# A change to a kernel

A Trainium2 kernel in raw Bass. Each change is traced through the code before it is run; then its result is given, and at the end why.

## The inputs

From the reference program:

~~~python
D_MODEL = 1024
BATCH = 1
SEQ = 1024
DEPTH = 1
DEC_BATCH = 1
DEC_SEQ = 32
PAST_LEN = 1024
CHUNK = 64
SSM_WIDTH = D_MODEL // 2
SSM_GROUP_CH = 16
SSM_GROUPS = SSM_WIDTH // SSM_GROUP_CH
SSM_STATE = 64
POOL_WIDTH = D_MODEL // 2
POOL_WINDOWS = (2, 4, 8, 16)
POOL_GROUPS = len(POOL_WINDOWS)
POOL_GROUP_CH = POOL_WIDTH // POOL_GROUPS
POOL_OUT_CH = D_MODEL // POOL_GROUPS
POOL_HIST = max(POOL_WINDOWS) - 1
IN_WIDTH = SSM_WIDTH + POOL_WIDTH + 2 * D_MODEL
D_FF = -(-8 * D_MODEL // (3 * 256)) * 256
RMS_EPS = 1e-6
A_RE_MAX = -1e-4
kernel_name = "s5_pool_gated_hybrid_stream_step"
~~~

The reference program's inputs, by name, type and shape:

~~~text
x_prompt: float32 [1, 1024, 1024]
x_sample: float32 [1, 32, 1024]
state_ssm_re: float32 [1, 1, 32, 64]
state_ssm_im: float32 [1, 1, 32, 64]
state_pool: float32 [1, 1, 15, 512]
g_mix: float32 [1, 1024]
w_in: float32 [1, 1024, 3072]
ssm_a_re: float32 [1, 32, 64]
ssm_a_im: float32 [1, 32, 64]
ssm_log_dt: float32 [1, 32]
ssm_b_re: float32 [1, 32, 64, 16]
ssm_b_im: float32 [1, 32, 64, 16]
ssm_c_re: float32 [1, 32, 16, 64]
ssm_c_im: float32 [1, 32, 16, 64]
ssm_d: float32 [1, 32, 16]
w_glu_a: float32 [1, 512, 1024]
w_glu_b: float32 [1, 512, 1024]
pool_w: float32 [1, 4, 128, 256]
pool_scale: float32 [1, 1024]
w_out: float32 [1, 1024, 1024]
g_ffn: float32 [1, 1024]
w_ffn_gate: float32 [1, 1024, 2816]
w_ffn_up: float32 [1, 1024, 2816]
w_ffn_down: float32 [1, 2816, 1024]
g_final: float32 [1024]
~~~

## The kernel

This version passes the check below. Parts that the changes do not touch are left out, as marked.

~~~python
from contextlib import ExitStack
import numpy as np
import concourse.bass as bass
from concourse import mybir
from concourse.alu_op_type import AluOpType as ALU
F32 = mybir.dt.float32
F32R = mybir.dt.float32r
I32 = mybir.dt.int32
ACT = mybir.ActivationFunctionType
ds = bass.ds
P = 128
D = 1024
SEQ, DEC = 1024, 32
T = SEQ + DEC
KD = D // P
BLK = T // 3
TT = -(-T // P)
W_SSM = W_POOL = D // 2
KS = W_SSM // P
G, H, NS = 32, 16, 64
PAIRS = G // 2
L = 8
NC = T // L
NCP = SEQ // L
NCG = NC + 1
SLOTS = NCG + 1
SEG, STEPS = 8, NCP // 8
WINDOWS = (2, 4, 8, 16)
HIST = 15
FF = 2816
FCH = FF // P // 2
EPS = 1e-6
# ... lines 33 to 38 stand in the diff
MAGIC = 12582912.0
S_GATE, T_GATE = 4, 4
S_POOL, T_POOL = 12, 12
# ... lines 42 to 45 left out
S_TAIL, T_TAIL = 102, 168
T_LAST = T_TAIL + 4
CHUNKS = ((0, 384), (384, 384), (768, 288))
def hybrid_layer(nc, t_in, t_out):
    ctx = ExitStack()
    with ctx:
        def sb(name, shape, dt=F32, stack=ctx):
            return stack.enter_context(nc.sbuf_tensor(name, shape, dt))
        def overlay(*tensors):
            with ExitStack() as stack:
                return [sb(n, s, d, stack) for n, s, d in tensors]
# ... lines 57 to 59 left out
        ones = sb("ones", [P, P])
        inv_count = sb("inv_count", [P, 4, 16])
        gains = sb("gains", [P, 4, KD])
# ... lines 63 to 65 left out
        rstd_row = sb("rstd_row", [P, T])
        ss = sb("ss", [P, 4, TT])
# ... lines 68 to 73 left out
        zeros = sb("zeros", [P, 16])
# ... lines 75 to 79 left out
        U, S, TO, CA, W, UT, pl_hi, pl_lo, gate_t = overlay(
# ... lines 81 to 89 left out
        _, WT = overlay(("pad1", [P, G * NCG], F32), ("WT", [P, 2, PAIRS, P], F32))
        q_space = G * NCG + 2 * PAIRS * SLOTS
        _, tmp_a, _, tmp_b = overlay(("pad2", [P, q_space], F32), ("tmp_a", [P, PAIRS * 9 * H], F32),
# ... lines 93 to 95 left out
        w_at = q_space + G * P + 2 * PAIRS * 9 * H
        _, x_t = overlay(("pad17", [P, w_at], F32), ("x_t", [P, XT_SLOTS, D], F32))
        diag, rstd_u = overlay(("diag", [P, TT, P], F32), ("rstd_u", [P, L, NCG], F32))
        _, gate0 = overlay(("pad24", [P, q_space + PAIRS * 9 * H], F32), ("gate0", [P, T], F32))
        _, gate1 = overlay(("pad25", [P, w_at + PAIRS * 9 * H], F32), ("gate1", [P, T], F32))
        _, gate_s = overlay(("pad26", [P, ut_at], F32), ("gate_s", [P, 2, T], F32))
        _, UP, sum_a, sum_b = overlay(("pad5", [P, ut_at], F32), ("UP", [P, T + 2 * HIST], F32),
                                      ("sum_a", [P, T + 2 * HIST], F32), ("sum_b", [P, T + 2 * HIST], F32))
        pl_at = ut_at + KS * L * NCG
        _, b_raw, prm, CT, BD = overlay(
            ("pad6", [P, pl_at], F32), ("b_raw", [P, 2, PAIRS, H], F32), ("prm", [P, 3, PAIRS], F32),
            ("CT", [P, 2, PAIRS, H], F32), ("BD", [P, 2, PAIRS, 2 * H], F32))
        _, BB, PW, pt, skip_k, K_sb = overlay(
            ("pad18", [P, pl_at + 2 * T], F32), ("BB", [P, 2, PAIRS, H], F32), ("PW", [P, 2, L + 1, PAIRS], F32),
            ("pt", [P, 30, PAIRS], F32), ("skip_k", [2 * H, PAIRS * H], F32), ("K_sb", [2 * H, PAIRS, P], F32))
        _, CA_st = overlay(("pad7", [P, w_at], F32), ("CA_st", [P, G, P], F32))
        _, S_st = overlay(("pad19", [P, w_at - 2 * PAIRS * 9 * H], F32), ("S_st", [P, G, NCG], F32))
        n_fill = 6 * (SEG - 1) * (STEPS - 1)
# ... lines 114 to 121 stand in the diff
                                   ("sig_s", [P, 2, T], F32))
        hT, _, hg_hi, hg_lo, sq, sq_sum = overlay(
            ("hT", [P, KD, T], F32), ("pad14", [P, q_space - KD * T], F32),
            ("hg_hi", [P, KD, T], F32R), ("hg_lo", [P, KD, T], F32R), ("sq", [P, 2, T], F32), ("sq_sum", [P, T], F32))
        sq_five = sq[:, :, :].rearrange("p a t -> p (a t)")[:, 0:5 * 384].rearrange("p (j c) -> p j c", j=5)
        base.close()
        f_hi, f_lo, f_g, f_s, f_u, f_h = overlay(
            ("f_hi", [P, 2, T], F32R), ("f_lo", [P, 2, T], F32R), ("f_g", [P, T], F32), ("f_s", [P, T], F32),
            ("f_u", [P, T], F32), ("f_h", [P, T], F32))
# ... lines 131 to 136 stand in the diff
        A3, B3 = bank_a[:, :, 0:BLK], bank_b[:, :, 0:BLK]
        def gate_at(n):
            return (gate0, gate1)[n][:, :] if n < 2 else gate_s[:, n % 2, :]
        def at_tile(buf, n):
            return buf[:, n, :] if isinstance(n, int) else buf[:, ds(n, 1), :].rearrange("p a t -> p (a t)")
        def last_bank(i):
            c = CHUNKS[i // KD][1]
            return (bank_a if i % 6 < 3 else bank_b)[:, i % 3, 0:c]
        def chunk(buf, i):
            c0, c = CHUNKS[i // KD]
            return buf[:, i % KD, c0:c0 + c]
        def sq_slot(i):
            b, n = i // KD, i % KD
            j = n - 3 if n > 5 else (5 * b + n - 1) % 3
            return sq_five[:, j, 0:CHUNKS[b][1]]
        def sq_adds(b):
            return KD - 1 + 5 * b
# ... lines 154 to 159 left out
        x_in = [sem(f"x_in{i}") for i in range(TT)]
        stage_in = [sem("stage_in0"), sem("stage_in1")]
        hi_ready, lo_ready = sem("hi_ready"), sem("lo_ready")
        tile_done, evac_done = sem("tile_done"), sem("evac_done")
        ones_ready, dve_step = sem("ones_ready"), sem("dve_step")
        x_squared, x_hi_ready, x_lo_ready = sem("x_squared"), sem("x_hi_ready"), sem("x_lo_ready")
        ms_ready, root_ready, diag_ready, row_ready, row_used = (
            sem("ms_ready"), sem("root_ready"), sem("diag_ready"), sem("row_ready"), sem("row_used"))
# ... lines 168 to 171 left out
        to_zero, k_ready, to_in = sem("to_zero"), sem("k_ready"), sem("to_in")
        ut_out, u_in = sem("ut_out"), sem("u_in")
# ... lines 174 to 179 left out
        y_out_dram, yt_in = sem("y_out_dram"), [sem(f"yt_in{n}") for n in range(KS)]
        y_sq, y_arg, y_sig, y_val, y_hi_ready, y_lo_ready = (
            sem("y_sq"), sem("y_arg"), sem("y_sig"), sem("y_val"), sem("y_hi_ready"), sem("y_lo_ready"))
# ... lines 183 to 185 left out
        ss_turned, hg_hi_ready, hg_lo_ready, sq_ready, sq_used = (
            sem("ss_turned"), sem("hg_hi_ready"), sem("hg_lo_ready"), sem("sq_ready"), sem("sq_used"))
        fs_ready, fh_ready, f_hi_ready, f_lo_ready = (
            sem("fs_ready"), sem("fh_ready"), sem("f_hi_ready"), sem("f_lo_ready"))
        y_scaled, y_stored = sem("y_scaled"), sem("y_stored")
# ... lines 191 to 206 left out
        def tok(tt):
            return min(P, T - tt * P)
        def slab3(slot):
            return stage[:, slot, :].rearrange("p (k n) -> p k n", n=P)
        def spill_mp(sp, g):
            for r in range(2):
                n = 2 * g + r
                sp.wait_ge(evac_done, T_POOL + 5 * g + 4 + r)
# ... lines 215 to 217 left out
        def _(sp):
            def slab(s, slot, pieces):
                if not (isinstance(s, int) and s < 2):
                    sp.wait_ge(lo_ready, s - 1)
                for i, (dst, src) in enumerate(pieces):
                    sp.dma_start(dst, src).then_inc(stage_in[slot], 16)
            def load_xs(k):
                sp.dma_start(xs[:, k, :], xT[k * P:(k + 1) * P, :]).then_inc(xs_in[k], 16)
            def load_x(tt):
                src = x_p[tt * P:(tt + 1) * P, :] if tt < SEQ // P else x_s
                if tt >= XT_SLOTS:
                    sp.wait_ge(x_squared, tt - XT_SLOTS + 1)
                sp.dma_start(x_t[0:tok(tt), tt % XT_SLOTS, :], src).then_inc(x_in[tt], 16)
            sp.dma_start(gains[:], t_in["p_gains"]).then_inc(gains_in, 16)
# ... lines 232 to 252 left out
            for tt in range(XT_SLOTS, TT):
                load_x(tt)
            def gate_slab(n):
                c0 = 2 * W_SSM + n * P
                slab(S_GATE + n, n % 2, [(slab3(n % 2), w_in[:, :, c0:c0 + P])])
            def spill_gate(n):
                sp.wait_ge(gs_sig, n + 1)
                sp.dma_start(gate_dram[n * P:(n + 1) * P, :], gate_at(n)).then_inc(gate_out[n % 2], 16)
            for n in range(4):
# ... lines 262 to 284 stand in the diff
                slab(S_POOL + 4 * g + i, i % 2, [(slab3(i % 2), w_in[:, :, c0:c0 + P])])
            def pool_w_slab(g):
                slab(S_POOL + 4 * g + 3, 1, [(stage[:, 1, 0:2 * P], pool_w[g])])
# ... lines 288 to 291 left out
            for g in range(4):
# ... lines 293 to 304 left out
                if g == 2:
# ... lines 306 to 309 left out
                    sp.wait_ge(y_out_dram, 16 * L)
                    for n in range(KS):
                        sp.dma_start(YT[:, n], y_dram[n * P:(n + 1) * P]).then_inc(yt_in[n], 16)
# ... lines 313 to 329 left out
            for n in range(KD):
                slab(S_OUT + n, n % 2, [(slab3(n % 2), w_o[:, :, n * P:(n + 1) * P])])
                if n == 1:
                    sp.wait_ge(tile_done, T_OUT)
                    for k in range(KD):
                        sp.dma_start(hT[:, k, :], xT[k * P:(k + 1) * P, :]).then_inc(xt_in[k], 16)
# ... lines 336 to 361 left out
        def _(pe):
            def tile(t, banks, slot, terms, hi, lo, ready=None, halfway=None):
                if not (isinstance(t, int) and t < 2):
                    pe.wait_ge(evac_done, t - 1)
                for i, (col, k) in enumerate(terms):
# ... lines 367 to 370 left out
                    for b in range(3):
                        for step, (w, x) in enumerate(((w_hi, hi), (w_hi, lo), (w_lo, hi))):
                            mm = pe.matmul(banks[:, b, 0:BLK], w[:, slot, col:col + P],
# ... lines 374 to 377 left out
            def rstd_rows(n, scaled, tail):
                pe.wait_ge(diag_ready, n)
                for tt in range(TT):
                    out = aux[:, tt // 4, (tt % 4) * P:(tt % 4 + 1) * P] if tt < 8 else tail
                    mm = pe.matmul(out, ones[0:tok(tt), :], scaled[0:tok(tt), tt, 0:tok(tt)], start=True, stop=True)
                mm.then_inc(row_ready, 1)
            def pair_pass(k, n, w, x, first, last):
                banks = bank_b if n else bank_a
                for b in range(3):
                    mm = pe.matmul(banks[:, b, 0:BLK], w[:, n, k * P:(k + 1) * P], x[:, k, b * BLK:(b + 1) * BLK],
# ... lines 388 to 400 left out
            for n in range(2):
                pe.wait_ge(lo_ready, n + 1)
                for k in range(KD):
                    mm = pair_pass(k, n, w_lo, x_hi, False, k == KD - 1)
# ... lines 405 to 410 left out
            def turn_k():
                pe.wait_ge(ca_ready, 1)
                pe.wait_ge(row_used, 1)
                for q in range(4):
                    if q >= 2:
                        pe.wait_ge(k_evac, q - 1)
                    for i in range(4):
                        for comp in range(2):
                            mm = pe.matmul(aux[0:2 * H, q % 2, i * P:(i + 1) * P], BD[:, comp, 4 * q + i, :],
                                           CA[:, comp, 4 * q + i, 0:P], start=(comp == 0), stop=(comp == 1))
                    mm.then_inc(k_turn, 1)
            def turn_w():
                pe.wait_ge(wt_ready, 1)
                pe.wait_ge(k_evac, 4)
                for r in range(8):
                    if r >= 2:
                        pe.wait_ge(w_evac, r - 1)
                    for i in range(4):
                        mm = pe.transpose(aux[:, r % 2, i * P:(i + 1) * P], WT[:, r // 4, 4 * (r % 4) + i, :], ident[:, :])
                    mm.then_inc(w_turn, 1)
# ... lines 431 to 444 left out
            def turn_v():
                pe.wait_ge(u_in, 16 * L)
                pe.wait_ge(w_evac, 8)
                for pr in range(PAIRS):
                    if pr >= 2:
                        pe.wait_ge(v_evac, pr - 1)
                    for comp in range(2):
                        for g2 in range(2):
                            mm = pe.matmul(aux[64 * g2:64 * g2 + 64, (pr + 1) % 2, comp * NCG:(comp + 1) * NCG],
                                           W[:, comp, pr, 64 * g2:64 * g2 + 64], U[:, 2 * pr + g2, :], start=True, stop=True)
                    mm.then_inc(v_turn, 1)
            def turn_y():
# ... lines 457 to 459 left out
                pe.wait_ge(to_in, 32 * L)
                for r in range(12):
                    g2, prs = r % 2, range(3 * (r // 2), min(3 * (r // 2) + 3, PAIRS))
                    if r >= 2:
                        pe.wait_ge(y_evac, r - 1)
                    for i, pr in enumerate(prs):
                        out = aux[:, g2, i * NCG:(i + 1) * NCG]
                        pe.matmul(out, TO[:, 2 * pr + g2, :], U[:, 2 * pr + g2, :], start=True, stop=False)
                        mm = pe.matmul(out, CA_st[:, 2 * pr + g2, :], S_st[:, 2 * pr + g2, :], start=False, stop=True)
                    mm.then_inc(y_turn, 1)
            for n in range(KD):
                pe.wait_ge(lo_ready, S_GATE + 1 + n)
# ... lines 472 to 482 stand in the diff
                if g == 1:
                    turn_y()
            pe.wait_ge(y_lo_ready, KS)
            with pe.Fori(0, 4) as m:
                for r in range(2):
                    pe.wait_ge(lo_ready, 2 * m + (S_GLU + 1 + r))
                    tile(4 * m + (T_GLU + 2 * r), bank_a, r, [(k * P, k) for k in range(KS)], y_hi, y_lo)
                    tile(4 * m + (T_GLU + 2 * r + 1), bank_b, r, [((KS + k) * P, k) for k in range(KS)], y_hi, y_lo)
            def sum_squares(n):
                pe.wait_ge(sq_used, (KD - 1) * n)
                pe.matmul(aux[:, 0, 0:TT], ones[:, :], zeros[:, 0:TT], start=True, stop=False, skip_group_check=True)
                for tt in range(TT):
                    mm = pe.matmul(aux[0:tok(tt), 0, tt:tt + 1], sq_sum[:, tt * P:tt * P + tok(tt)], ones[:, 0:1],
                                   start=False, stop=False, skip_group_check=True)
                mm.then_inc(ss_turned, 1)
# ... lines 498 to 533 left out
            def last_down(i, f):
                (c0, c), n, out = CHUNKS[i // KD], i % KD, last_bank(i)
                hi, lo = (f2_hi, f2_lo) if f else (f_hi, f_lo)
                wh, wl = (w_hi, w_lo) if f else (w2_hi, w2_lo)
                for r in range(2):
                    col = r * 4 * P + (n % 4) * P
                    for step, (w, x) in enumerate(((wh, hi), (wh, lo), (wl, hi))):
                        mm = pe.matmul(out, w[:, n // 4, col:col + P], x[:, r, c0:c0 + c],
                                       start=(f == 0 and r == 0 and step == 0), stop=(f == 1 and r == 1 and step == 2))
# ... lines 543 to 554 stand in the diff
                    pe.wait_ge(lo_ready, S_TAIL + 5 + i // 4)
                pe.wait_ge(evac_done, T_TAIL + 3 + i // 3)
                last_down(i, 0)
            pe.wait_ge(f_lo_ready, 2 * FCH)
            for i in range(3 * KD):
                if i >= 6:
                    pe.wait_ge(evac_done, T_LAST + i - 5)
                    last_down(i, 0)
                if i in (0, 4):
                    pe.wait_ge(lo_ready, S_TAIL + 7 + i // 4)
# ... lines 565 to 571 stand in the diff
                act.wait_ge(stage_in[slot], landed)
                if done is not None:
                    act.wait_ge(tile_done, done)
                act.activation(to[:, slot, 0:cols], stage[:, slot, 0:cols], ACT.Copy).then_inc(hi_ready, 1)
            def landed(s):
                return 16 * (s // 2 + 1) + (64 if s >= S_OUT else 16 * ((s - S_GLU) // 2 + 1) if s >= S_GLU else 0)
            def half(s, h):
                act.wait_ge((second_in if h else stage_in)[s], 16)
                cols = slice(h * SLAB // 2, (h + 1) * SLAB // 2)
                act.activation(w_hi[:, s, cols], stage[:, s, cols], ACT.Copy).then_inc(hi_ready if h else first_half, 1)
            def take_hi(k):
                act.wait_ge(xs_in[k], 16)
                act.activation(x_hi[:, k, :], xs[:, k, :], ACT.Copy, scale=gains[:, 0, k:k + 1]).then_inc(x_hi_ready, 1)
            def square(tt):
                act.wait_ge(x_in[tt], 16)
                row = x_t[0:tok(tt), tt % XT_SLOTS, :]
                act.activation(row, row, ACT.Square, accum_out=ss[0:tok(tt), 0, tt:tt + 1]).then_inc(x_squared, 1)
            def raw_u(n):
# ... lines 590 to 596 left out
                ins.then_inc(evac_done, 1)
# ... lines 598 to 621 left out
            def root(n):
                act.wait_ge(ms_ready, n)
                act.activation(ss[:, 1, :], ss[:, 0, :], ACT.Sqrt).then_inc(root_ready, 1)
            split(4, 0, landed(4), 3)
            raw_u(2)
            root(1)
            split(5, 1, landed(5), 4)
            act.wait_ge(row_ready, 1)
            raw_u(3)
            def gate(n):
                act.wait_ge(evac_done, T_GATE + n + 1)
                act.activation(gate_at(n), gate_at(n), ACT.Sigmoid).then_inc(gs_sig, 1)
            def split_gate(n):
                split(S_GATE + n, n % 2, landed(S_GATE + n), T_GATE + n - 1)
# ... lines 636 to 654 stand in the diff
                    act.activation(W[:, r // 4, 4 * (r % 4):4 * (r % 4) + 4, :],
                                   aux[:, r % 2, :].rearrange("p (i c) -> p i c", i=4), ACT.Copy).then_inc(w_evac, 1)
            def sigmoid_p(g, r):
                act.wait_ge(evac_done, 5 * g + T_POOL + 2 + r)
# ... lines 659 to 676 stand in the diff
                    act.wait_ge(s_ready, comp + 1)
                    for g2 in range(2):
                        act.activation(S_st[64 * comp:64 * comp + 64, g2:G:2, :], S[64 * g2:64 * g2 + 64, comp, :, 0:NCG],
                                       ACT.Copy).then_inc(s_stacked, 1)
                act.activation(out_state.rearrange("p s c q -> p c q s"), S[:, :, :, NCP:NCG + 1:NCG - NCP],
                               ACT.Copy).then_inc(st_evac, 1)
            def take_y():
                for r in range(12):
                    g2, n = r % 2, min(3, PAIRS - 3 * (r // 2))
# ... lines 686 to 700 stand in the diff
                split(n + (S_GLU + 2), r, count, None)
                act.wait_ge(merged_ready, n + 1)
                act.activation(at_tile(x_hi, n), at_tile(merged, n), ACT.Copy).then_inc(m_hi_ready, 1)
# ... lines 704 to 727 stand in the diff
            for n in (6, 7):
                glu(n, n % 2, landed(S_OUT + n - 6))
            def squares(n, i0, src):
                if n >= 3:
                    act.wait_ge(sq_used, i0 + n - 2)
                act.activation(sq[:, n % 2, :] if n else sq_sum[:, :], src, ACT.Square).then_inc(sq_ready, 1)
            for n in range(KD):
                split(S_OUT + n + 2, n % 2, landed(S_OUT + n + 2), T_OUT + n + 1)
                act.wait_ge(evac_done, T_OUT + n + 1)
                act.activation(hg_hi[:, n, :], hT[:, n, :], ACT.Copy, scale=gains[:, 1, n:n + 1]).then_inc(hg_hi_ready, 1)
                squares(n, 0, hT[:, n, :])
            def sig_f(t_gate):
                act.wait_ge(evac_done, t_gate + 1)
                act.activation(f_s[:, :], f_g[:, :], ACT.Sigmoid).then_inc(fs_ready, 1)
            def hi_f(r, count, to=f_hi):
                act.wait_ge(fh_ready, count)
                act.activation(to[:, r, :], f_h[:, :], ACT.Copy).then_inc(f_hi_ready, 1)
# ... lines 745 to 753 left out
            with act.Fori(1, FCH - 1) as c:
# ... lines 755 to 764 left out
                split(s0 + 7, 1, l0 + 48, t0 + 12)
                hi_f(1, 2 * c + 2)
            split(S_TAIL + 2, 0, landed(S_TAIL + 2), T_TAIL + 1)
            sig_f(T_TAIL)
            split(S_TAIL + 3, 1, landed(S_TAIL + 3), T_TAIL + 2)
            hi_f(0, 2 * FCH - 1, f2_hi)
            split(S_TAIL + 4, 0, landed(S_TAIL + 4), None, to=w2_hi)
            sig_f(T_TAIL + 2)
            split(S_TAIL + 5, 1, landed(S_TAIL + 5), None, to=w2_hi)
            split(S_TAIL + 6, 0, landed(S_TAIL + 6), T_TAIL + 3)
# ... lines 775 to 785 stand in the diff
                        act.wait_ge(ss_turned, 1 + b)
# ... lines 787 to 793 stand in the diff
        def _(pool):
            def lo(s, slot, cols=SLAB, hi=w_hi, to=w_lo):
                pool.wait_ge(hi_ready, s + 1)
                pool.tensor_tensor(to[:, slot, 0:cols], stage[:, slot, 0:cols], hi[:, slot, 0:cols],
# ... lines 798 to 802 left out
            pool.memset(TO[:, :, :], 0.0).then_inc(to_zero, 1)
# ... lines 804 to 808 left out
            for n in range(KD):
                lo(S_OUT + n + 2, n % 2)
                if n:
                    pool.wait_ge(sq_ready, n + 1)
                    if n >= 2:
                        pool.wait_ge(sq_used, n - 1)
                    pool.tensor_tensor(sq_sum[:, :], sq_sum[:, :], sq[:, n % 2, :], ALU.add).then_inc(sq_used, 1)
# ... lines 816 to 822 left out
            for b, (c0, c) in enumerate(CHUNKS):
                for n in range(1, 6):
                    pool.wait_ge(sq_ready, KD * (b + 1) + n + 1)
                    pool.wait_ge(sq_used, sq_adds(b) + n - 1)
                    pool.tensor_tensor(sq_sum[:, c0:c0 + c], sq_sum[:, c0:c0 + c], sq_slot(KD * b + n),
                                       ALU.add).then_inc(sq_used, 1)
        @block.vector
        def _(dve):
            steps = [0]
            def then(ins):
                steps[0] += 1
                ins.then_inc(dve_step, 1)
                dve.wait_ge(dve_step, steps[0])
            def tt_(out, a, b, op):
                return dve.tensor_tensor(out, a, b, op)
            MUL, ADD, SUB = ALU.mult, ALU.add, ALU.subtract
            dve.memset(zeros[:, :], 0.0)
            dve.memset(ss[:, :, :], 1.0)
            dve.memset(ones[:, :], 1.0).then_inc(ones_ready, 1)
            dve.wait_ge(gains_in, 16)
            for k in range(KD):
                dve.wait_ge(xs_in[k], 16)
# ... lines 845 to 852 stand in the diff
                then(tt_(ss[:, 3, c], ss[:, 2, c], ss[:, 2, c], MUL))
                then(tt_(ss[:, 3, c], ss[:, 3, c], ss[:, 0, c], MUL))
                then(dve.tensor_scalar(ss[:, 3, c], ss[:, 3, c], -0.5, 1.5, MUL, ADD))
                then(tt_(ss[:, 2, c], ss[:, 2, c], ss[:, 3, c], MUL))
                tt_(scaled[:, :, :], ident[:, :].unsqueeze(1).to_broadcast([P, w, P]),
                    ss[:, 2, c].unsqueeze(2).to_broadcast([P, w, P]), MUL).then_inc(diag_ready, 1)
            def take_rows(n, tail):
                dve.wait_ge(row_ready, n)
                dve.tensor_copy(rstd_row[:, 0:SEQ], aux[:, :, :].rearrange("p b c -> p (b c)"))
                if n == 1:
                    dve.wait_ge(evac_done, 4)
                dve.tensor_copy(rstd_row[:, SEQ:T], tail[:, 2, 384:384 + DEC]).then_inc(row_used, 1)
# ... lines 865 to 886 left out
            def scale_u(n):
                dve.wait_ge(evac_done, n + 1)
# ... lines 889 to 947 left out
            def scale_all_u():
# ... lines 949 to 955 left out
                dve.wait_ge(u_scaled, KS)
            def gate(n):
                dve.wait_ge(tile_done, T_GATE + n + 1)
                if n >= 2:
                    dve.wait_ge(gate_out[n % 2], 16 * (n // 2))
                tt_(b3(gate_at(n)), bank3(T_GATE + n), b3(rstd_row[:, :]), MUL).then_inc(evac_done, 1)
            def bank3(t):
                return B3 if t % 2 else A3
            def take_pool(g):
# ... lines 965 to 978 left out
                tt_(UP[:, 2 * HIST + SEQ:], banks[:, 2, BLK - DEC:BLK], rstd_row[:, SEQ:], MUL).then_inc(evac_done, 1)
                dve.wait_ge(evac_done, t0 + 1)
                src, dst = UP, sum_a
                for k in range(g + 1):
# ... lines 983 to 985 left out
                    src, dst = dst, (sum_b if dst is sum_a else sum_a)
# ... lines 987 to 990 left out
                tt_(dst[:, 0:16], head[:, :], UP[:, HIST:HIST + 16], SUB).then_inc(pooled_ready, 1)
                dve.wait_ge(pooled_hi, g + 1)
                tt_(pl_lo[:, :], dst[:, 0:T], pl_hi[:, :], SUB).then_inc(pooled_lo, 1)
            big = [P, PAIRS, L + 1, H]
# ... lines 995 to 998 left out
            ca = [CA[:, c].rearrange("p q (k h) -> p q k h", h=H) for c in range(2)]
            tt_(big_of(tmp_a), ct[0], pw[0], MUL)
# ... lines 1001 to 1006 stand in the diff
                                     SUB).then_inc(ca_ready, 1)
            mid = [P, PAIRS, L, H]
            def mid_of(t):
                return t[:, 0:PAIRS * L * H].rearrange("p (q k h) -> p q k h", q=PAIRS, h=H)
# ... lines 1011 to 1025 stand in the diff
            skip = skip_k[:, :].rearrange("h (q c) -> h q c", q=PAIRS)
# ... lines 1027 to 1034 stand in the diff
            then(dve.tensor_scalar(neg_a[:, 1, :], a8pow[:, 1, STEPS - 1, :], -1.0, None, MUL))
            gate(3)
            def mark(ins):
# ... lines 1038 to 1063 left out
            def scan_ends(s0, s1):
                for s in range(s0, s1):
                    advance(both[:, :, :, s, STEPS - 1], both[:, :, :, s - 1, STEPS - 1], STEPS - 1)
# ... lines 1067 to 1069 left out
            def scan_fill(c):
                for q0, w in ((0, 6), (6, 5), (11, 5)):
# ... lines 1072 to 1081 left out
                    then(tt_(sc_a[:, 0:n], sc_a[:, 0:n], sc_b[:, 0:n], SUB if c == 0 else ADD))
                    if q0 == 11:
                        tt_(dst, dst, u1, ADD).then_inc(s_ready, 1)
                        dve.wait_ge(s_ready, c + 1)
                    else:
                        then(tt_(dst, dst, u1, ADD))
            def scan_start():
                dve.wait_ge(v_evac, PAIRS)
# ... lines 1090 to 1121 stand in the diff
                if g:
                    dve.wait_ge(mp_out[r], 16 * g)
                tt_(b3(gate_t[:, r, :]), bank3(t), b3(rstd_row[:, :]), MUL).then_inc(evac_done, 1)
            def pool_last(g, r):
                t = 5 * g + T_POOL + 3 + r
                dve.wait_ge(gp_sig, 2 * g + r + 1)
                dve.wait_ge(tile_done, t + 1)
                dve.scalar_tensor_tensor(b3(gate_t[:, r, :]), bank3(t), gains[:, 3, 2 * g + r:2 * g + r + 1],
                                         b3(gate_t[:, r, :]), MUL, MUL).then_inc(evac_done, 1)
            for g in range(4):
# ... lines 1132 to 1149 stand in the diff
                    dve.wait_ge(merged_ready, n)
                dve.wait_ge(gate_in[r], m * 16 + 16)
                tt_(b3(glu_a[:, :]), A3, b3(sig_s[:, r, :]), MUL).then_inc(evac_done, 1)
                dve.wait_ge(evac_done, n * 2 + (T_GLU + 1))
                dve.wait_ge(b_sig, n + 1)
                tt_(glu_a[:, :], glu_a[:, :], glu_b[:, :], MUL).then_inc(evac_done, 1)
                dve.wait_ge(evac_done, n * 2 + (T_GLU + 2))
                dve.wait_ge(mp_in[r], m * 16 + 16)
                tt_(at_tile(merged, n), glu_a[:, :], pool_t[:, r, :], ADD).then_inc(merged_ready, 1)
                dve.wait_ge(m_hi_ready, n + 1)
                tt_(at_tile(x_lo, n), at_tile(merged, n), at_tile(x_hi, n), SUB).then_inc(m_lo_ready, 1)
# ... lines 1161 to 1165 left out
            for n in range(KD):
                dve.wait_ge(tile_done, T_OUT + n + 1)
                dve.wait_ge(xt_in[n], 16)
                tt_(b3(hT[:, n, :]), B3 if n % 2 else A3, b3(hT[:, n, :]), ADD).then_inc(evac_done, 1)
                dve.wait_ge(hg_hi_ready, n + 1)
                dve.scalar_tensor_tensor(hg_lo[:, n, :], hT[:, n, :], gains[:, 1, n:n + 1], hg_hi[:, n, :], MUL,
                                         SUB).then_inc(hg_lo_ready, 1)
# ... lines 1173 to 1175 left out
            def hidden(r, t_gate, t_up, n, step):
                dve.wait_ge(tile_done, t_gate + 1)
                tt_(b3(f_g[:, :]), A3, b3(rstd_row[:, :]), MUL).then_inc(evac_done, 1)
                dve.wait_ge(evac_done, t_gate + 1)
                dve.wait_ge(fs_ready, n + 1)
                tt_(f_g[:, :], f_g[:, :], f_s[:, :], MUL).then_inc(dve_step, 1)
                dve.wait_ge(tile_done, t_up + 1)
                tt_(b3(f_u[:, :]), B3, b3(rstd_row[:, :]), MUL).then_inc(evac_done, 1)
                dve.wait_ge(dve_step, step)
                dve.wait_ge(evac_done, t_up + 1)
                tt_(f_h[:, :], f_g[:, :], f_u[:, :], MUL).then_inc(fh_ready, 1)
            def hidden_lo(r, n, hi=f_hi, lo=f_lo):
                dve.wait_ge(f_hi_ready, n + 1)
                tt_(lo[:, r, :], f_h[:, :], hi[:, r, :], SUB).then_inc(f_lo_ready, 1)
            def add_down(t0, n):
                dve.wait_ge(tile_done, t0 + n + 1)
                tt_(b3(hT[:, n, :]), B3 if n % 2 else A3, b3(hT[:, n, :]), ADD).then_inc(evac_done, 1)
            def add_last(i):
# ... lines 1194 to 1213 stand in the diff
                hidden_lo(r, r)
            with dve.Fori(1, FCH - 1) as c:
                t0 = 12 * c + (T_LOOP - 12)
# ... lines 1217 to 1225 left out
            hidden(1, T_TAIL + 2, T_TAIL + 3, last + 1, base_step + last + 2)
            steps[0] = base_step + 2 * FCH
            hidden_lo(1, last + 1, f2_hi, f2_lo)
# ... lines 1229 to 1238 stand in the diff
                scale_last(2 * KD + n)
INPUTS = ["x_prompt", "x_sample", "state_ssm_re", "state_ssm_im", "state_pool", "g_mix", "w_in", "ssm_a_re", "ssm_a_im",
          "ssm_log_dt", "ssm_b_re", "ssm_b_im", "ssm_c_re", "ssm_c_im", "ssm_d", "w_glu_a", "w_glu_b", "pool_w",
          "pool_scale", "w_out", "g_ffn", "w_ffn_gate", "w_ffn_up", "w_ffn_down", "g_final"]
OUTPUTS = {"y": (D, T), "states": (P, 2, 2, PAIRS), "pool": (P, 2, 4, HIST)}
# ... lines 1244 to 1275 left out
~~~

## The check

Each version is built for the chip and then run in the instruction-level simulator with its race detector on. The run must end, and the outputs must be finite and agree with the reference within bounds. A version can fail by a data race, a semaphore race, a deadlock, NaN or inf, wrong values, a read of memory that it has not written, or a refusal by the build. The simulator fills memory that was never written with NaN and refuses most reads of bytes that still belong to an earlier tile.

## Change 1, to the kernel above

~~~diff
--- before.py
+++ after.py
@@ -33,6 +33,7 @@
 XT_SLOTS = 4
 SLAB = 8 * P
 GELU_C = 2.0 * 0.7978845608028654
+GELU_S = 0.044715 ** 0.5
 TWO_PI = (6.28125, 0.0019350051879882812, 3.019916050561733e-07)
 LN2 = (0.693359375, -2.12194440e-4)
 EXP_POLY = [1.0 / 5040, 1.0 / 720, 1.0 / 120, 1.0 / 24, 1.0 / 6, 0.5, 1.0]
@@ -114,8 +115,8 @@
         _, sc_a, sc_b = overlay(("pad20", [P, pl_at + 4 * T], F32), ("sc_a", [P, n_fill], F32), ("sc_b", [P, n_fill], F32))
         y_hi, y_lo = overlay(("y_hi", [P, KS, T], F32R), ("y_lo", [P, KS, T], F32R))
         _, YT = overlay(("pad9", [P, q_space], F32), ("YT", [P, KS, L, NCG], F32))
-        _, ge_a, ge_b, ge_c = overlay(("pad10", [P, w_at], F32), ("ge_a", [P, L * NCG], F32),
-                                      ("ge_b", [P, L * NCG], F32), ("ge_c", [P, T], F32))
+        _, ge_a, ge_b, ge_c = overlay(("pad10", [P, q_space + KS * L * NCG], F32), ("ge_a", [P, 2, L * NCG], F32),
+                                      ("ge_b", [P, 2, L * NCG], F32), ("ge_c", [P, 2, T], F32))
         _, merged = overlay(("pad11", [P, q_space], F32), ("merged", [P, KD, T], F32))
         _, glu_a, glu_b = overlay(("pad12", [P, w_at], F32), ("glu_a", [P, T], F32), ("glu_b", [P, T], F32))
         _, pool_t, sig_s = overlay(("pad13", [P, ut_at], F32), ("pool_t", [P, 2, T], F32),
@@ -131,6 +132,7 @@
         _, f2_hi, f2_lo = overlay(("pad15", [P, 8 * T], F32), ("f2_hi", [P, 2, T], F32R), ("f2_lo", [P, 2, T], F32R))
         _, w2_hi, w2_lo = overlay(("pad22", [P, 12 * T], F32), ("w2_hi", [P, 2, SLAB], F32R), ("w2_lo", [P, 2, SLAB], F32R))
         (diag2,) = overlay(("diag2", [P, TT, P], F32))
+        _, diag3 = overlay(("pad23", [P, 4 * T], F32), ("diag3", [P, 3, P], F32))
         bank_a = ctx.enter_context(nc.psum_tensor("bank_a", [P, 3, 512], F32))
         bank_b = ctx.enter_context(nc.psum_tensor("bank_b", [P, 3, 512], F32))
         aux = ctx.enter_context(nc.psum_tensor("aux", [P, 2, 512], F32))
@@ -262,23 +264,30 @@
                 gate_slab(n)
             sp.wait_ge(u_scaled, KS)
             sp.dma_start(u_dram.rearrange("(n p) j c -> p n j c", p=P), UT[:, :, :, :]).then_inc(ut_out, 16)
+            spill_gate(0)
+            gate_slab(4)
             sp.wait_ge(ut_out, 16)
             for i in range(L):
                 sp.dma_start(U[16 * i:16 * i + 16, :, :],
                              u_dram[:, L - 1 - i, :].rearrange("(g h) c -> h g c", h=H)).then_inc(u_in, 16)
-            spill_gate(0)
-            gate_slab(4)
             spill_gate(1)
             gate_slab(5)
             spill_gate(2)
+            sp.wait_ge(k_ready, 1)
+            sp.wait_ge(to_zero, 1)
+            for i in range(L):
+                j = L - 1 - i
+                for g2 in range(2):
+                    sp.dma_start(TO[16 * i:16 * i + 16, g2:G:2, 16 * j:P],
+                                 K_sb[16 * g2:16 * g2 + 16, :, 0:P - 16 * j]).then_inc(to_in, 16)
             gate_slab(6)
             spill_gate(3)
+            gate_slab(7)
             sp.wait_ge(v_turn, PAIRS)
             for comp in range(2):
                 for g2 in range(2):
                     sp.dma_start(CA_st[64 * comp:64 * comp + 64, g2:G:2, :],
                                  CA[64 * g2:64 * g2 + 64, comp, :, H:9 * H]).then_inc(ca_stacked, 16)
-            gate_slab(7)
             spill_gate(4)
             def pool_slab(g, i):
                 c0 = W_SSM + g * P if i == 0 else 2 * W_SSM + D + (2 * g + i - 1) * P
@@ -472,11 +481,11 @@
                 if n == 1:
                     pe.wait_ge(row_used, 1)
                 tile(T_GATE + n, bank_b if n % 2 else bank_a, n % 2, ALL, x_hi, x_lo)
-                if n == 1:
+                if n == 2:
                     turn_k()
-                if n == 2:
+                if n == 3:
                     turn_w()
-                if n == 3:
+                if n == 4:
                     turn_v()
             for g in range(4):
                 pool_group(g)
@@ -543,12 +552,26 @@
                 return mm
             def chunk_squares(b):
                 c0, c = CHUNKS[b]
-                pe.wait_ge(sq_used, sq_adds(b + 1))
-                pe.matmul(aux[:, b % 2, 0:c], ones[:, :], sq_sum[:, c0:c0 + c], start=True, stop=False)
-                for n in (6, 7):
-                    pe.wait_ge(sq_ready, KD * (b + 1) + n + 1)
-                    mm = pe.matmul(aux[:, b % 2, 0:c], ones[:, :], sq_slot(KD * b + n), start=False, stop=(n == 7))
+                pe.matmul(aux[:, 0, 3 * b:3 * b + 3], ones[:, :], zeros[:, 0:3], start=True, stop=False, skip_group_check=True)
+                for n in (5, 6, 7):
+                    if n == 5:
+                        pe.wait_ge(sq_used, sq_adds(b + 1))
+                    else:
+                        pe.wait_ge(sq_ready, KD * (b + 1) + n + 1)
+                    src = sq_sum[:, c0:c0 + c] if n == 5 else sq_slot(KD * b + n)
+                    for j in range(3):
+                        t = tok(3 * b + j)
+                        mm = pe.matmul(aux[0:t, 0, 3 * b + j:3 * b + j + 1], src[:, j * P:j * P + t], ones[:, 0:1],
+                                       start=False, stop=False, skip_group_check=True)
                 mm.then_inc(ss_turned, 1)
+            def chunk_rows(b):
+                pe.wait_ge(diag_ready, 3 + b)
+                if b:
+                    pe.wait_ge(y_scaled, KD * b)
+                for j in range(3):
+                    t = tok(3 * b + j)
+                    mm = pe.matmul(aux[:, 1, j * P:j * P + t], ones[0:t, :], diag3[0:t, j, 0:t], start=True, stop=True)
+                mm.then_inc(row_ready, 1)
             pe.wait_ge(f_lo_ready, 2 * FCH - 2)
             for i in range(6):
                 if i in (0, 4):
@@ -565,7 +588,10 @@
                 last_down(i, 1).then_inc(tile_done, 1)
                 if i >= KD and i % KD == 0:
                     chunk_squares(i // KD - 1)
+                if i > KD and i % KD == 2:
+                    chunk_rows(i // KD - 1)
             chunk_squares(2)
+            chunk_rows(2)
         @block.scalar
         def _(act):
             def split(s, slot, landed, done, cols=SLAB, to=w_hi):
@@ -636,19 +662,14 @@
             split_gate(2)
             gate(0)
             split_gate(3)
+            gate(1)
+            split_gate(4)
             for q in range(4):
                 act.wait_ge(k_turn, q + 1)
                 act.activation(K_sb[:, 4 * q:4 * q + 4, :], aux[0:2 * H, q % 2, :].rearrange("h (i c) -> h i c", i=4),
                                ACT.Copy).then_inc(k_evac, 1)
-            gate(1)
-            act.wait_ge(k_ready, 1)
-            act.wait_ge(to_zero, 1)
-            for i in range(L):
-                j = L - 1 - i
-                for g2 in range(2):
-                    act.dma_start(TO[16 * i:16 * i + 16, g2:G:2, 16 * j:P],
-                                  K_sb[16 * g2:16 * g2 + 16, :, 0:P - 16 * j]).then_inc(to_in, 16)
-            split_gate(4)
+            gate(2)
+            split_gate(5)
             def take_w():
                 for r in range(8):
                     act.wait_ge(w_turn, r + 1)
@@ -659,18 +680,17 @@
                 act.activation(gate_t[:, r, :], gate_t[:, r, :], ACT.Sigmoid).then_inc(gp_sig, 1)
             act.wait_ge(gate_out[1], 16)
             take_w()
-            gate(2)
-            split_gate(5)
             gate(3)
+            split_gate(6)
+            gate(4)
+            split_gate(7)
             for pr in range(PAIRS):
                 act.wait_ge(v_turn, pr + 1)
                 act.activation(S[:, :, pr, 1:NCG + 1], aux[:, (pr + 1) % 2, 0:2 * NCG].rearrange("p (a c) -> p a c", a=2),
                                ACT.Copy).then_inc(v_evac, 1)
-            for n in range(4, KD):
-                if n < KD - 2:
-                    split_gate(n + 2)
-                else:
-                    split(S_POOL + n - (KD - 2), n % 2, landed(S_POOL + n - (KD - 2)), T_POOL + n - (KD - 1))
+            gate(5)
+            for n in (6, 7):
+                split(S_POOL + n - (KD - 2), n % 2, landed(S_POOL + n - (KD - 2)), T_POOL + n - (KD - 1))
                 gate(n)
             def stack_states():
                 for comp in range(2):
@@ -686,15 +706,19 @@
                     act.wait_ge(y_turn, r + 1)
                     act.activation(U[:, 6 * (r // 2) + g2:6 * (r // 2) + 2 * n:2, :],
                                    aux[:, g2, 0:n * NCG].rearrange("p (i c) -> p i c", i=n), ACT.Copy).then_inc(y_evac, 1)
-            def gelu(n):
-                act.wait_ge(yt_in[n], 16)
-                if n:
-                    act.wait_ge(y_val, n)
-                act.activation(ge_a[:, :], YT[:, n].rearrange("p j c -> p (j c)"), ACT.Square).then_inc(y_sq, 1)
-                act.wait_ge(y_arg, n + 1)
-                act.activation(ge_b[:, :], ge_a[:, :], ACT.Sigmoid, scale=GELU_C).then_inc(y_sig, 1)
-                act.wait_ge(y_val, n + 1)
-                act.activation(y_hi[:, n, :], ge_c[:, :], ACT.Copy).then_inc(y_hi_ready, 1)
+            def gelu(pair):
+                for n in pair:
+                    act.wait_ge(yt_in[n], 16)
+                    if n >= 2:
+                        act.wait_ge(y_val, n - 1)
+                    act.activation(ge_a[:, n % 2, :], YT[:, n].rearrange("p j c -> p (j c)"), ACT.Square,
+                                   scale=GELU_S).then_inc(y_sq, 1)
+                for n in pair:
+                    act.wait_ge(y_arg, n + 1)
+                    act.activation(ge_b[:, n % 2, :], ge_a[:, n % 2, :], ACT.Sigmoid, scale=GELU_C).then_inc(y_sig, 1)
+                for n in pair:
+                    act.wait_ge(y_val, n + 1)
+                    act.activation(y_hi[:, n, :], ge_c[:, n % 2, :], ACT.Copy).then_inc(y_hi_ready, 1)
             def glu(n, r, count):
                 act.wait_ge(tile_done, n * 2 + (T_GLU + 2))
                 act.activation(b3(glu_b[:, :]), B3, ACT.Sigmoid).then_inc(b_sig, 1)
@@ -704,24 +728,23 @@
             for g in range(4):
                 s0, t0 = 4 * g + S_POOL, 5 * g + T_POOL
                 split(s0 + 2, 0, landed(s0 + 2), t0 + 1)
+                if g == 1:
+                    stack_states()
                 act.wait_ge(pooled_ready, g + 1)
                 act.activation(pl_hi[:, :], (sum_b if g % 2 == 0 else sum_a)[:, 0:T], ACT.Copy).then_inc(pooled_hi, 1)
                 act.dma_start(t_out["pool"][:, 0, g, :], UP[:, SEQ:SEQ + HIST]).then_inc(pool_out, 16)
                 act.dma_start(t_out["pool"][:, 1, g, :], UP[:, T + HIST:T + 2 * HIST]).then_inc(pool_out, 16)
-                if g == 3:
-                    gelu(2)
                 split(s0 + 3, 1, landed(s0 + 3), t0 + 2, cols=2 * P)
                 sigmoid_p(g, 0)
-                if g >= 2:
-                    gelu(0 if g == 2 else 3)
+                if g == 2:
+                    gelu((0, 1))
                 split(s0 + 4, 0, landed(s0 + 4), t0 + 3)
                 sigmoid_p(g, 1)
                 split(s0 + 5, 1, landed(s0 + 5), t0 + 5)
                 if g == 1:
-                    stack_states()
                     take_y()
                 if g == 2:
-                    gelu(1)
+                    gelu((2, 3))
             with act.Fori(0, 3) as m:
                 for r in range(2):
                     glu(2 * m + r, r, 32 * m + (landed(S_GLU) + 32))
@@ -775,11 +798,12 @@
             hi_f(1, 2 * FCH, f2_hi)
             split(S_TAIL + 7, 1, landed(S_TAIL + 7), T_TAIL + 4)
             def chunk_root(b):
-                c = CHUNKS[b][1]
                 act.wait_ge(ms_ready, 3 + b)
-                act.activation(f_s[:, 0:c], f_g[:, 0:c], ACT.Sqrt).then_inc(root_ready, 1)
+                cols = slice(3 * b, 3 * b + 3)
+                act.activation(ss[:, 1, cols], ss[:, 0, cols], ACT.Sqrt).then_inc(root_ready, 1)
             for i in range(3 * KD):
-                n, b, (c0, c) = i % KD, i // KD, CHUNKS[i // KD]
+                n, (c0, c) = i % KD, CHUNKS[i // KD]
+                b = i // KD
                 act.wait_ge(evac_done, T_LAST + i + 1)
                 if n > 5:
                     if b:
@@ -787,7 +811,7 @@
                 elif n and 5 * b + n > 3:
                     act.wait_ge(sq_used, KD - 1 + 5 * b + n - 3)
                 act.activation(sq_slot(i) if n else sq_sum[:, c0:c0 + c], chunk(hT, i), ACT.Square).then_inc(sq_ready, 1)
-                if b and n == 1:
+                if b and n == 0:
                     chunk_root(b - 1)
             chunk_root(2)
         @block.gpsimd
@@ -845,8 +869,8 @@
                 dve.wait_ge(x_hi_ready, k + 1)
                 dve.scalar_tensor_tensor(x_lo[:, k, :], xs[:, k, :], gains[:, 0, k:k + 1], x_hi[:, k, :], MUL,
                                          SUB).then_inc(x_lo_ready, 1)
-            def inverse_root(n, mean_in, scaled):
-                c, w = slice(0, TT), TT
+            def inverse_root(n, mean_in, scaled, c=slice(0, TT)):
+                w = c.stop - c.start
                 dve.tensor_scalar(ss[:, 0, c], mean_in, 1.0 / D, EPS, MUL, ADD).then_inc(ms_ready, 1)
                 dve.wait_ge(root_ready, n)
                 then(dve.reciprocal(ss[:, 2, c], ss[:, 1, c]))
@@ -1001,6 +1025,7 @@
             then(tt_(big_of(tmp_b), ct[1], pw[1], MUL))
             then(tt_(ca[0], big_of(tmp_a), big_of(tmp_b), SUB))
             scale_all_u()
+            gate(0)
             tt_(big_of(tmp_a), ct[0], pw[1], MUL)
             then(tt_(big_of(tmp_b), ct[1], pw[0], MUL))
             dve.scalar_tensor_tensor(CA[:, 1].rearrange("p q c -> p (q c)"), tmp_a[:, :], -1.0, tmp_b[:, :], MUL,
@@ -1011,15 +1036,16 @@
             pw = [PW[:, c, 0:L, :].rearrange("p k q -> p q k").unsqueeze(3).to_broadcast(mid) for c in range(2)]
             bb = [BB[:, c].unsqueeze(2).to_broadcast(mid) for c in range(2)]
             wt = [WT[:, c].rearrange("p q (k h) -> p q k h", h=H) for c in range(2)]
-            gate(0)
+            gate(1)
             dve.wait_ge(ca_ready, 1)
             tt_(mid_of(tmp_a), bb[0], pw[0], MUL)
             then(tt_(mid_of(tmp_b), bb[1], pw[1], MUL))
             then(tt_(wt[0], mid_of(tmp_a), mid_of(tmp_b), SUB))
-            gate(1)
             tt_(mid_of(tmp_a), bb[0], pw[1], MUL)
             then(tt_(mid_of(tmp_b), bb[1], pw[0], MUL))
             tt_(wt[1], mid_of(tmp_a), mid_of(tmp_b), ADD).then_inc(wt_ready, 1)
+            dve.wait_ge(ut_out, 16)
+            gate(2)
             dve.wait_ge(k_evac, 4)
             dve.wait_ge(inv_in, 64)
             lag0 = K_sb[:, :, 0:H]
@@ -1027,8 +1053,6 @@
             then(tt_(skip, eye2[:, :].unsqueeze(1).to_broadcast([2 * H, PAIRS, H]),
                      d_skip[:, :].unsqueeze(2).to_broadcast([2 * H, PAIRS, H]), MUL))
             tt_(lag0, lag0, skip, ADD).then_inc(k_ready, 1)
-            dve.wait_ge(ut_out, 16)
-            gate(2)
             then(dve.tensor_copy(a8pow[:, :, 0, :], PW[:, :, L, :]))
             powers(a8pow, STEPS, tp1, tp2)
             then(dve.tensor_scalar(neg_a[:, 0, :], a8pow[:, 1, 0, :], -1.0, None, MUL))
@@ -1090,32 +1114,34 @@
                 dve.wait_ge(to_in, 32 * L)
                 then(dve.memset(S[:, :, :, 0:1], 0.0))
                 then(dve.tensor_copy(S[:, :, :, NCP + 1], state0[:, :, :]))
+            gate(4)
             scan_start()
             scan_steps(1, 5)
-            gate(4)
+            gate(5)
             scan_steps(5, 9)
-            gate(5)
+            gate(6)
             scan_steps(9, 13)
-            gate(6)
+            gate(7)
             scan_steps(13, STEPS)
-            scan_ends(1, 3)
-            gate(7)
-            scan_ends(3, SEG)
+            scan_ends(1, SEG)
             scan_sample()
-            def gelu(n):
-                y = YT[:, n].rearrange("p j c -> p (j c)")
-                dve.wait_ge(y_sq, n + 1)
-                then(dve.tensor_scalar(ge_a[:, :], ge_a[:, :], 0.044715, 1.0, MUL, ADD))
-                tt_(ge_a[:, :], ge_a[:, :], y, MUL).then_inc(y_arg, 1)
-                dve.wait_ge(y_sig, n + 1)
-                if n:
-                    dve.wait_ge(y_hi_ready, n)
-                s = ge_b[:, :].rearrange("p (j c) -> p j c", c=NCG)
-                tt_(ge_c[:, 0:SEQ].rearrange("p (c j) -> p j c", j=L), YT[:, n, :, 0:NCP], s[:, :, 0:NCP], MUL)
-                tt_(ge_c[:, SEQ:T].rearrange("p (c j) -> p j c", j=L), YT[:, n, :, NCP + 1:], s[:, :, NCP + 1:],
-                    MUL).then_inc(y_val, 1)
-                dve.wait_ge(y_hi_ready, n + 1)
-                tt_(y_lo[:, n, :], ge_c[:, :], y_hi[:, n, :], SUB).then_inc(y_lo_ready, 1)
+            def gelu(pair):
+                for n in pair:
+                    y = YT[:, n].rearrange("p j c -> p (j c)")
+                    dve.wait_ge(y_sq, n + 1)
+                    dve.scalar_tensor_tensor(ge_a[:, n % 2, :], ge_a[:, n % 2, :], 1.0, y, ADD, MUL).then_inc(y_arg, 1)
+                for n in pair:
+                    dve.wait_ge(y_sig, n + 1)
+                    if n >= 2:
+                        dve.wait_ge(y_hi_ready, n - 1)
+                    s = ge_b[:, n % 2, :].rearrange("p (j c) -> p j c", c=NCG)
+                    c = ge_c[:, n % 2, :]
+                    tt_(c[:, 0:SEQ].rearrange("p (c j) -> p j c", j=L), YT[:, n, :, 0:NCP], s[:, :, 0:NCP], MUL)
+                    tt_(c[:, SEQ:T].rearrange("p (c j) -> p j c", j=L), YT[:, n, :, NCP + 1:], s[:, :, NCP + 1:],
+                        MUL).then_inc(y_val, 1)
+                for n in pair:
+                    dve.wait_ge(y_hi_ready, n + 1)
+                    tt_(y_lo[:, n, :], ge_c[:, n % 2, :], y_hi[:, n, :], SUB).then_inc(y_lo_ready, 1)
             def pool_gate(g, r):
                 t = 5 * g + T_POOL + 1 + r
                 dve.wait_ge(tile_done, t + 1)
@@ -1132,18 +1158,16 @@
                 take_pool(g)
                 if g == 0:
                     scan_fill(0)
-                if g == 3:
-                    gelu(2)
                 pool_gate(g, 0)
-                if g >= 2:
-                    gelu(0 if g == 2 else 3)
+                if g == 2:
+                    gelu((0, 1))
                 pool_gate(g, 1)
                 for r in range(2):
                     pool_last(g, r)
                 if g == 0:
                     scan_fill(1)
                 if g == 2:
-                    gelu(1)
+                    gelu((2, 3))
             def merge(n, m, r):
                 dve.wait_ge(tile_done, n * 2 + (T_GLU + 1))
                 if not (isinstance(n, int) and n == 0):
@@ -1194,20 +1218,15 @@
                 dve.wait_ge(tile_done, T_LAST + i + 1)
                 tt_(chunk(hT, i), last_bank(i), chunk(hT, i), ADD).then_inc(evac_done, 1)
             def chunk_rstd(b):
-                c0, c = CHUNKS[b]
-                mean, root, tmp, row = f_g[:, 0:c], f_s[:, 0:c], f_u[:, 0:c], rstd_row[:, c0:c0 + c]
                 dve.wait_ge(ss_turned, 2 + b)
-                dve.tensor_scalar(mean, aux[:, b % 2, 0:c], 1.0 / D, EPS, MUL, ADD).then_inc(ms_ready, 1)
-                dve.wait_ge(root_ready, 3 + b)
-                then(dve.reciprocal(row, root))
-                then(dve.scalar_tensor_tensor(tmp, row, -0.5, row, MUL, MUL))
-                then(tt_(tmp, tmp, mean, MUL))
-                then(dve.scalar_tensor_tensor(row, tmp, 1.5, row, ADD, MUL))
+                inverse_root(3 + b, aux[:, 0, 3 * b:3 * b + 3], diag3, slice(3 * b, 3 * b + 3))
             def scale_last(i):
-                c0, c = CHUNKS[i // KD]
+                c = CHUNKS[i // KD][1]
+                dve.wait_ge(row_ready, 3 + i // KD)
+                dve.wait_ge(evac_done, T_LAST + i + 1)
                 dve.wait_ge(sq_ready, KD + i + 1)
-                dve.scalar_tensor_tensor(chunk(hT, i), chunk(hT, i), gains[:, 2, i % KD:i % KD + 1], rstd_row[:, c0:c0 + c],
-                                         MUL, MUL).then_inc(y_scaled, 1)
+                dve.scalar_tensor_tensor(chunk(hT, i), chunk(hT, i), gains[:, 2, i % KD:i % KD + 1], aux[:, 1, 0:c], MUL,
+                                         MUL).then_inc(y_scaled, 1)
             base_step = steps[0]
             for r in range(2):
                 hidden(r, T_FFN + 2 * r, T_FFN + 2 * r + 1, r, base_step + r + 1)
@@ -1229,10 +1248,10 @@
             for i in range(3 * KD):
                 n, b = i % KD, i // KD
                 add_last(i)
-                if b and n == 1:
+                if b and n == 0:
                     chunk_rstd(b - 1)
-                if b and 3 <= n:
-                    for m in ((0, 1), (2, 3), (4, 5), (6,), (7,))[n - 3]:
+                if b and n >= 3:
+                    for m in ((0, 1), (2, 3), (4, 5), (6, 7), ())[n - 3]:
                         scale_last(KD * (b - 1) + m)
             chunk_rstd(2)
             for n in range(KD):
~~~

### Trace

1. Hunks in order.
 - Constants: `GELU_S` is new.
 - Overlays: `ge_a`, `ge_b`, `ge_c` become two-slot and move to `q_space + KS*L*NCG`. `diag3` is new at 4·T.
 - SP: `spill_gate(0)` and `gate_slab(4)` move ahead of the `U` loads. The `TO` scatter moves in from ACT. `gate_slab(7)` moves ahead of the `v_turn` wait.
 - PE gates: `turn_k`, `turn_w`, `turn_v` move from n = 1, 2, 3 to n = 2, 3, 4.
 - PE tail: `chunk_squares` writes columns of `aux[:, 0]`; `chunk_rows` writes `aux[:, 1]`.
 - ACT: gate splits, sigmoids and K/W/V evacuations are reordered; `stack_states` moves earlier; gelu works in pairs; `chunk_root` works on `ss`.
 - DVE: `inverse_root` takes a column slice; gates are reordered; gelu is paired; `scale_last` reads `aux[:, 1]`.

2. Do the relocated gelu buffers overlap live data? T = 1056, NCG = 133, L·NCG = 1064. Offsets in floats from `q_space`: `YT` 0..4256, `ge_a` 4256..6384, `ge_b` 6384..8512, `ge_c` 8512..10624. TO is 0..4096, CA (and S_st within it) starts at 4096, W/CA_st starts at 8704. ACT writes `ge_a` only after `yt_in[n]`, whose DMA follows `y_out_dram`, downstream of `turn_y`, the last reader of S_st and CA_st. `merged` (0..8448) and `glu_a` overlap the gelu buffers, but their writes wait for GLU tiles, which PE starts after `pe.wait_ge(y_lo_ready, KS)`. This closes.

3. Gelu arithmetic: Square with scale sqrt(0.044715) gives 0.044715·y², then (that + 1)·y. The old pair of instructions gave the same. Pair handshakes: for pair (2,3), `act.wait_ge(y_val, n - 1)` needs 1 and 2, produced by pair (0,1). DVE `y_hi_ready, n - 1` likewise protects `ge_c`. No cycle appears there.

4. The gate phase is a five-engine handshake, so its counts need running. `tile_done` is 4 after the four U tiles; gate tile n brings it to 5 + n, as DVE's `dve.wait_ge(tile_done, T_GATE + n + 1)` expects. `split_gate(n)` waits `T_GATE + n - 1` = 3 + n, which is completion of gate tile n − 2, the last user of weight slot n % 2.

5. First trips. PE tiles 0, 1, 2 need lo of gates 0 to 2 and, for tile 2, `evac_done` 5 from DVE `gate(0)`, now ahead of `ca_ready`. ACT: `split_gate(2)` needs tile_done 5 (tile 0), `split_gate(3)` needs 6, `split_gate(4)` needs 7 (tile 2). PE then enters `turn_k`, which comes after tile 2. ACT's K evacuation follows `split_gate(4)`, so everything it needs is before `turn_k` on PE. `gate(1)` on ACT needs evac_done 6, and DVE issues it without needing `k_evac`. SP's `gate_slab(4)` needs lo_ready 7 and `spill_gate(0)` needs gs_sig 1. This trip runs.

6. Middle trip. PE tile 3 needs lo_ready 8 and evac_done 6; then `turn_w`. ACT: `gate(2)` needs evac_done 7; DVE runs `gate(2)` before `dve.wait_ge(k_evac, 4)`, having waited `ut_out`. `split_gate(5)` needs tile_done 8, which is tile 3, already issued before `turn_w`. Then `take_w` answers `w_turn`. The last split before the evacuation needs the tile just ahead of the turn. W's overlap with `gate1` is held by `act.wait_ge(gate_out[1], 16)`, from `spill_gate(1)`.

7. Third trip. PE tile 4 needs lo_ready 9 and evac_done 7, both met. PE then enters `turn_v` under `if n == 4`, before tile 5. It issues pr = 0 and 1; at pr = 2 it waits `pe.wait_ge(v_evac, pr - 1)`, that is v_evac ≥ 1.

8. Who raises v_evac? Only ACT's `for pr in range(PAIRS)` loop. ACT's order ahead of it is `gate(3)`, `split_gate(6)`, `gate(4)`, `split_gate(7)`. `gate(3)` needs evac_done 8: DVE's `gate(3)` runs after `k_ready`. `split_gate(6)` needs tile_done 9, which is tile 4, done; its slab comes after SP's `k_ready` and `to_zero` waits. `gate(4)` needs DVE's `gate(4)`, which now precedes `scan_start` and needs gate_out[0] = 32 from `spill_gate(2)`, available.

9. Then `split_gate(7)`: `split(S_GATE + 7, 1, ..., T_GATE + 6)` executes `act.wait_ge(tile_done, 10)`. Value 10 means gate tile 5 is complete. Tile 5 is behind `turn_v` in PE's program. PE is stopped inside `turn_v` at v_evac ≥ 1, and ACT cannot reach the evacuation loop until tile_done is 10. tile_done stays at 9. Could another instruction raise it? The remaining visible producers, PE tiles and `last_down`, are all later on PE. Could the queue let ACT skip ahead? The Trainium skill calls ScalarE a strict FIFO, and the wait is in ACT's own stream.

10. Check against the old order: `turn_v` followed tile 3, and the last split before the V loop was `split_gate(5)`, needing 8, tile 3. The move shifted the turn by one tile but the splits by two. Others join the wait: DVE in `scan_start` at `v_evac, PAIRS`, SP at `v_turn, PAIRS`.

11. Places before the stall. The `TO` scatter on SP keeps both its waits, `k_ready` and `to_zero`; K_sb's ACT writes are ordered through DVE's `k_evac` wait. `gate(0)` writes offset 2304 onward, just past `tmp_a` (0..2304). `gate(1)` lies 2304 past `w_at`; the pads placing `tmp_b`, and Pool's waits before the `TO` memset, are left out. `gate(2)` keeps `ut_out` before it. No race shows in the printed lines here.

12. Tail, briefly: `chunk_rows` waits `y_scaled` before reusing `aux[:, 1]`, and `ss` column slices are three wide. It is not reached.

13. Weighing: the ACT/PE cycle is independent of timing and comes before the gelu and the tail. The forecast is a hang: PE on v_evac ≥ 1, ACT on tile_done ≥ 10.

Verdict before the run: it deadlocks (chance of passing: 3 in 100).

### Result

The version deadlocked.

~~~text
DeadlockException: Deadlock detected!
simulate(): machine quiescent with 64 timeline(s) still parked — deadlock:
  core 0 I-1208: parked on SemWait { wait: SyncWait { sync_type: semaphore, id: 169, ant_name: Some("v_evac"), wait_mode: sem_ge_imm, wait_value: Some(1), wait_reg: None }, receive_overhead_ns: 29 }
  core 0 I-145: parked on SemWait { wait: SyncWait { sync_type: semaphore, id: 168, ant_name: Some("v_turn"), wait_mode: sem_ge_imm, wait_value: Some(16), wait_reg: None }, receive_overhead_ns: 0 }
  core 0 I-4672: parked on SemWait { wait: SyncWait { sync_type: semaphore, id: 129, ant_name: Some("tile_done"), wait_mode: sem_ge_imm, wait_value: Some(10), wait_reg: None }, receive_overhead_ns: 8 }
[cut]
~~~

## Trying a fix

Steps 7 to 9 found it: I-1208 is PE's `v_evac` 1 wait, I-4672 is ACT's `tile_done` 10 wait in `split_gate(7)`, I-145 is SP at `v_turn` 16; the message is cut. `split_gate(7)` must follow the V evacuation loop.

~~~diff
--- before.py
+++ after.py
@@ -684,9 +684,9 @@
             split_gate(6)
             gate(4)
-            split_gate(7)
             for pr in range(PAIRS):
                 act.wait_ge(v_turn, pr + 1)
                 act.activation(S[:, :, pr, 1:NCG + 1], aux[:, (pr + 1) % 2, 0:2 * NCG].rearrange("p (a c) -> p a c", a=2),
                                ACT.Copy).then_inc(v_evac, 1)
+            split_gate(7)
             gate(5)
             for n in (6, 7):
~~~

Before the V loop ACT now needs at most `tile_done` 9, which tile 4 supplies before `turn_v`. Draining the turn lets PE reach tile 5, which raises the count to 10 for `split_gate(7)`. The order of splits and sigmoids stays. The remaining risk is what the stall hid: the earlier `stack_states` overwrites `CA`, likely guarded in left-out lines, and the paired gelu and new tail have not run. Their printed counts close. Chance of passing: 77 in 100.

The patched version passed the check.

The pass confirms that the wait cycle is gone and that nothing behind it, the paired gelu and the new tail included, fails in the simulator; the patched version was not run on a chip. The patch cures the fault and adds no wait. It gives up splitting gate slab 7 before the V evacuation. Running `turn_v()` under `n == 5` would break the same cycle by the printed counts; it was not run. The forecast's "likely guarded" for `stack_states` guessed at left-out lines.

## Why change 1 failed

The deciding rule comes from the code: a wait must not stand ahead of the instructions that let its own producer proceed. The Trainium skill's page on PSUM calls the ScalarE queue strict FIFO, so the later evacuations cannot pass it. Before the change, the last split ahead of the V loop needed a tile that PE had issued before `turn_v()`. A chip would hang too (not run there), since the semaphore cycle does not depend on timing.

The trace in hindsight. The forecast of a deadlock was right. Steps 7 to 9 decided it and hold, and the message bears out their counts, with SP parked where step 10 put it. DVE parked in `scan_start` remains likely, as the printed list does not show it.

Step 11 leaves the placement of `tmp_b` and Pool's waits before the `TO` memset to left-out lines. The patched version keeps the order of the gates on DVE, the gelu overlays, the `TO` scatter and the tail of the change, so its pass settles those doubts for the simulator only. The trace named no second fault, and none showed once the cycle was gone.

To carry over. When a change moves a PE phase and its evacuations by some tiles, recount every wait placed before the evacuation loop on the engine that runs it: here the `tile_done` counts must be reached by tiles PE issues before that phase.
